# A change to a kernel

A Trainium2 kernel in Tile for eight cores. Each change is traced through the code before it is run; then its result is given, and at the end why.

## The inputs

From the reference program:

~~~python
D_MODEL = 1024
BATCH = 1
SEQ = 1024
DEPTH = 1
HEAD_DIM = D_MODEL // 16
CONV_HEADS = 6
POOL_GROUPS = 4
SGU_HEADS = 6
CONV_W = CONV_HEADS * HEAD_DIM
POOL_W = POOL_GROUPS * HEAD_DIM
SGU_W = SGU_HEADS * HEAD_DIM
D_MIX = CONV_W + POOL_W + SGU_W
D_IN = 3 * CONV_W + POOL_W + 2 * SGU_W
CONV_K = 3
POOL_WINDOWS = (2, 4, 8, 16)
CHUNK = 128
N_EXPERTS = 32
N_GROUPS = 4
EXPERTS_PER_GROUP = N_EXPERTS // N_GROUPS
TOP_K = 2
D_FF = D_MODEL // 2
ROW_BLOCK = 128
ADA_CHUNKS = 6
DEEPNORM_ALPHA = (2 * DEPTH) ** 0.25
DEEPNORM_BETA = (8 * DEPTH) ** -0.25
LN_EPS = 1e-5
kernel_name = "hybrid_conv_pool_sgu_grouped_moe_deepnorm"
_drawn_inputs = setup_float32
def setup_float32(seed: int = 0) -> dict:
    key = jax.random.key(0)
    ks = jax.random.split(key, 24)
    f32 = jnp.float32
    nrm = lambda k, shape, sc: jax.random.normal(k, shape, f32) * sc
    L, D = DEPTH, D_MODEL
    return {
        "x": nrm(ks[0], (BATCH, SEQ, D), 1.0),
        "c": nrm(ks[1], (BATCH, D), 1.0),
        "w_ada": nrm(ks[2], (L, D, ADA_CHUNKS * D), 0.5 * D ** -0.5),
        "b_ada": nrm(ks[3], (L, ADA_CHUNKS * D), 0.01),
        "w_in": nrm(ks[4], (L, D, D_IN), D ** -0.5),
        "conv_w": nrm(ks[5], (L, CONV_K, CONV_W), CONV_K ** -0.5),
        "conv_b": nrm(ks[6], (L, CONV_W), 0.01),
        "pool_w": nrm(ks[7], (L, POOL_GROUPS, HEAD_DIM, HEAD_DIM), HEAD_DIM ** -0.5),
        "pool_scale": 1.0 + nrm(ks[8], (L, POOL_W), 0.1),
        "sgu_ln_g": 1.0 + nrm(ks[9], (L, SGU_W), 0.01),
        "sgu_ln_b": nrm(ks[10], (L, SGU_W), 0.01),
        "sgu_w": nrm(ks[11], (L, SGU_HEADS, CHUNK, CHUNK), CHUNK ** -0.5),
        "sgu_b": 1.0 + nrm(ks[12], (L, SGU_HEADS, CHUNK), 0.01),
        "w_out": nrm(ks[13], (L, D_MIX, D), DEEPNORM_BETA * D_MIX ** -0.5),
        "ln1_g": 1.0 + nrm(ks[14], (L, D), 0.01),
        "ln1_b": nrm(ks[15], (L, D), 0.01),
        "w_router": nrm(ks[16], (D, N_EXPERTS), D ** -0.5),
        "b_router": nrm(ks[17], (N_EXPERTS,), 0.01),
        "w_gate": nrm(ks[18], (L, N_EXPERTS, D, D_FF), D ** -0.5),
        "w_up": nrm(ks[19], (L, N_EXPERTS, D, D_FF), D ** -0.5),
        "w_down": nrm(ks[20], (L, N_EXPERTS, D_FF, D), DEEPNORM_BETA * D_FF ** -0.5),
        "ln2_g": 1.0 + nrm(ks[21], (L, D), 0.01),
        "ln2_b": nrm(ks[22], (L, D), 0.01),
    }
def setup_float32(seed=0):
    import zlib
    import numpy as np
    out = dict(_drawn_inputs(seed))
    spreads = {}
    factors = {'b_ada': 3.76,
     'conv_b': 23.793,
     'pool_scale': 6.601,
     'sgu_ln_g': 23.529,
     'sgu_ln_b': 37.513,
     'sgu_b': 25.058,
     'ln1_g': 4.267,
     'ln1_b': 4.443,
     'b_router': 5.821,
     'ln2_g': 170.983,
     'ln2_b': 172.814}
    for name, (base, spread) in spreads.items():
        noise = np.random.default_rng([zlib.crc32(name.encode()), seed]).standard_normal(out[name].shape)
        drawn = base * np.exp(spread * noise) if base else spread * noise
        out[name] = __import__('jax').numpy.asarray(drawn.astype(out[name].dtype))
    for name, factor in factors.items():
        out[name] = (out[name] * factor).astype(out[name].dtype)
    return out
def setup_inputs():
    return {k: jnp.asarray(v).astype(jnp.bfloat16) for k, v in setup_float32(0).items()}
~~~

## The kernel

This version passes the check below. Parts that the changes do not touch are left out, as marked.

~~~python
import numpy as np
from concourse.libnrt import PhysicalAddress, get_dma_mask_from_physical, logical_to_physical_core_id
import concourse.bass as bass
from concourse import mybir
BF = mybir.dt.bfloat16
F16 = mybir.dt.float16
F32 = mybir.dt.float32
U32 = mybir.dt.uint32
I32 = mybir.dt.int32
ALU = mybir.AluOpType
ACTF = mybir.ActivationFunctionType
ALPHA = 2.0 ** 0.25
EPS = 1e-5
YS = 1.0 / 16
ALL = [list(range(8))]
# ... lines 16 to 24 left out
def kernel(tc, ins, outs):
    nc = tc.nc
    out = outs[0]
    V, S, G, PE, SP = nc.vector, nc.scalar, nc.gpsimd, nc.tensor, nc.sync
# ... lines 29 to 41 left out
    hd = nc.dram_tensor("hd", [1024, 1024], BF)
    yd = [nc.dram_tensor(f"yd{h}", [1152, 512], BF) for h in range(2)]
    pid = nc.partition_id()
    QB = 32
    SYNC = mybir.DependencyInfo(mybir.DependencyClass.Sync, mybir.DependencyReason.DATA)
    X = mybir.AxisListType.X
    with tc.sbuf_pool(name="wp", bufs=1) as wp, tc.sbuf_pool(name="cp", bufs=1) as cp:
        wall = wp.tile([128, 4, 12288], BF, name="wall")
# ... lines 50 to 52 left out
        idf = cp.tile([128, 128], F32, name="idf")
        idb = cp.tile([128, 128], BF, name="idb")
        tri = cp.tile([128, 128], BF, name="tri")
        trige = cp.tile([128, 128], BF, name="trige")
        onesb = cp.tile([128, 128], BF, name="onesb")
        onesf = cp.tile([128, 128], F32, name="onesf")
        iota1 = cp.tile([128, 128], BF, name="iota1")
# ... lines 60 to 64 left out
        pk = cp.tile([32, 128], BF, name="pk")
        pkaT = cp.tile([128, 16], F32, name="pkaT")
        pkT = cp.tile([128, 32], F32, name="pkT")
        xa = cp.tile([128, 1024], BF, name="xa")
        ada_all = cp.tile([128, 8, 6], F32, name="ada_all")
        adac = ada_all[:].rearrange("p a b -> p (a b)")
        A2 = cp.tile([128, 8], F32, name="A2")
        cols = cp.tile([128, 4, 8], BF, name="cols")
        B2 = cp.tile([128, 8], F32, name="B2")
        rbias = cp.tile([128, 32], F32, name="rbias")
        csb = cp.tile([128, 32], F32, name="csb")
        meta = cp.tile([128, 4], F32, name="meta")
        metaA = cp.tile([128, 8, 4], F32, name="metaA")
        lrow = [cp.tile([128, 1024], BF, name=f"lrow{i}") for i in range(4)]
        l1g, l1b, l2g, l2b = lrow
        g2bc = cp.tile([128, 1024], F32, name="g2bc")
        dmy = cp.tile([1, 8], F32, name="dmy")
        mp_cm = tc.sbuf_pool(name="mp", bufs=1)
        mp = mp_cm.__enter__()
        xhl = mp.tile([16, 1024], BF, name="xhl")
        wa = wall[:, 2, 0:6144].rearrange("p (k f) -> p k f", k=8)
# ... lines 86 to 88 left out
        wsn = mp.tile([128, 6, 128], BF, name="wsn")
        wsT = mp.tile([128, 6, 128], BF, name="wsT")
        pw = mp.tile([128, 2, 128], BF, name="pw")
# ... lines 92 to 94 left out
        wrf = mp.tile([128, 8, 32], BF, name="wrf")
        brr = mp.tile([1, 32], BF, name="brr")
        lnr = wall[0:1, 2, 6144:10240].rearrange("p (i f) -> p i f", i=4)
        wl = []
        def load(o, i, lag=3, after=None):
            d = SP.dma_start(out=o, in_=i)
            if after is not None:
                tc.add_manual_dep(d.ins, after.name, SYNC, reason="loads give way to an exchange")
            if len(wl) >= lag:
                tc.add_manual_dep(d.ins, wl[-lag].ins.name, SYNC, reason="load throttle")
            wl.append(d)
# ... lines 106 to 116 stand in the diff
            (tab[:], tab_d[bass.ds(pid, 1)].rearrange("o p f -> (o p) f")),
            (pk[0:8, :], ins["ln1_g"][0].rearrange("(r q) -> r q", q=128)),
            (pk[8:16, :], ins["ln1_b"][0].rearrange("(r q) -> r q", q=128)),
            (pk[16:25, :], ins["conv_w"][0].rearrange("k (r q) -> (k r) q", q=128)),
            (pk[25:28, :], ins["conv_b"][0].rearrange("(r q) -> r q", q=128)),
# ... lines 122 to 132 left out
        for c0, n in ((1792, 384), (1152, 256), (1408, 384), (384, 384), (768, 384), (0, 384)):
            for kh in range(2):
                ks = slice(4 * kh, 4 * kh + 4)
                dst = winA[:, ks, c0:c0 + n] if c0 < 1152 else winB[:, ks, c0 - 1152:c0 - 1152 + n]
# ... lines 137 to 142 left out
        for hf in range(2):
# ... lines 144 to 163 left out
        V.memset(mhalf[:], -0.5)
        dumpc = cp.tile([128, 1], F32, name="dumpc")
        i4 = cp.tile([128, 4], F32, name="i4")
        pcm = cp.tile([128, 1], F32, name="pcm")
        V.tensor_scalar(pcm[:], pcol[:], -128.0, None, ALU.add)
# ... lines 169 to 175 stand in the diff
            PE.transpose(pkps[:, 0:14], pka[0:14, :], idb[0:14, 0:14])
            V.tensor_copy(pkaT[:, 0:14], pkps[:, 0:14])
            csil = mp.tile([128, 8], F32, name="csil")
            c2 = mp.tile([128, 8, 2], BF, name="c2")
            S.activation(csil[:], pkaT[:, 0:8], ACTF.Silu)
            V.tensor_copy(c2[:, :, 0], csil[:])
# ... lines 182 to 190 stand in the diff
            V.tensor_add(ada_o[:], ada_t[:], adps[:, :, 1])
            with tc.collective(replica_groups=ALL, shared_outs=[ada_all[:]], sems=1, stream="a") as cc:
# ... lines 193 to 210 stand in the diff
                    return S.activation(t[:, k], xT[:, k, n0:144], ACTF.Identity, bias=adac[:, k:k + 1], scale=sc1[:, k:k + 1])
                return eng.tensor_scalar(t[:, k], xT[:, k, n0:144], sc1[:, k:k + 1], adac[:, k:k + 1], ALU.mult, ALU.add)
            for k, eng in enumerate((V, V, V, V, V, S, S, S)):
                hblk(eng, hT, k, 0)
            for k, eng in enumerate((V, V, V, S, S, S, G, G)):
                h_ins = hblk(eng, hf32, k, 16)
                if eng is S:
# ... lines 218 to 234 stand in the diff
                for k in range(8):
                    PE.matmul(dst, wcol(col, 128, k), hT[:, k, n0:n0 + n], start=(start and k == 0), stop=(stop and k == 7))
# ... lines 237 to 242 stand in the diff
            for k in range(8):
                PE.matmul(vps[:], hL[:, k], wcol(1792, 384, k), start=False, stop=(k == 7))
            pz = mp.tile([128, 2, 144], F32, name="pz")
            S.copy(pz[:], pps[:])
            vst = mp.tile([128, 6], F32, name="vst")
# ... lines 248 to 266 left out
            g1bc = mp.tile([128, 1024], F32, name="g1bc", tag="bigA")
            A2bc = mp.tile([128, 1024], F32, name="A2bc")
            B2bc = mp.tile([128, 1024], F32, name="B2bc")
            g1lo = mp.tile([128, 8], BF, name="g1lo")
            V.tensor_copy(cols[:, 0], adac[:, 16:24])
            V.tensor_sub(g1lo[:], adac[:, 16:24], cols[:, 0])
# ... lines 273 to 303 stand in the diff
            s8 = mp.tile([128, 144], F32, name="s8")
            s16 = mp.tile([128, 144], F32, name="s16")
            G.tensor_add(s2[:, :, 1:144], pz[:, :, 1:144], pz[:, :, 0:143])
            G.tensor_add(s4[:, :, 3:144], s2[:, :, 3:144], s2[:, :, 1:142])
            G.tensor_add(s8[:, 7:144], s4[:, 1, 7:144], s4[:, 1, 3:140])
# ... lines 309 to 311 left out
            G.tensor_scalar(plf[64:128, 0], s4[64:128, 0, 16:144], rcw[64:128, 0:1], None, ALU.mult)
            G.tensor_scalar(plf[0:64, 1], s8[0:64, 16:144], rcw[0:64, 1:2], None, ALU.mult)
            G.tensor_scalar(plf[64:128, 1], s16[64:128, 16:144], rcw[64:128, 1:2], None, ALU.mult)
            G.tensor_mul(plf[:, :, 0:16], plf[:, :, 0:16], cnt)
            plb = mp.tile([128, 2, 128], F16, name="plb")
# ... lines 317 to 338 stand in the diff
            cv = mp.tile([128, 3, 128], F32, name="cv", tag="vn")
            for b in range(3):
                w = lambda i: pkT[:, C_CW + 3 * i + b:C_CW + 3 * i + b + 1]
# ... lines 342 to 348 stand in the diff
                    PE.matmul(mps[:, b], onesb[0:1, :], sgb[:, h], start=True, stop=False)
                    PE.matmul(mps[:, b], vb[:, 128 * b:128 * b + 128], wsT[:, h], start=False, stop=False)
# ... lines 351 to 372 stand in the diff
                sl = slice(c0, c0 + n)
                for i, b in enumerate((5, 6, 7, 3, 4, 0, 1, 2)):
                    if b >= 5:
                        PE.matmul(ops_[:], yL[:, b - 5], wout[:, b, sl], start=(i == 0), stop=False)
                    PE.matmul(ops_[:], yT[:, b], wout[:, b, sl], start=False, stop=(i == 7))
                V.tensor_mul(r1[:, sl], ops_[:], g1bc[:, sl])
# ... lines 379 to 393 stand in the diff
            lgm = cp.tile([128, 32], F32, name="lgm")
            lg = cp.tile([128, 32], F32, name="lg")
            V.bn_aggr(ag1[:], st1[:].rearrange("p a b -> p (a b)"))
            G.tensor_scalar(rs1[:], ag1[:, 1:2], EPS, None, ALU.add)
# ... lines 398 to 448 stand in the diff
            gs = ep.tile([128, 8], F32, name="gs")
            V.memset(gs[:], -1.0)
            V.tensor_add(gs[:, 0:4], t8[:, :, 0], t8[:, :, 1])
            gm = ep.tile([128, 8], F32, name="gm")
            gi = ep.tile([128, 8], U32, name="gi")
# ... lines 454 to 469 left out
            V.reciprocal(sm[:], sm[:])
            V.tensor_scalar(meta[:, 2:4], tm[:, 0:2], sm[:], None, ALU.mult)
            with tc.collective(replica_groups=ALL, shared_outs=[metaA[:]], sems=1, stream="m") as cc:
                (recv,) = cc.sems
                inc = cc.remote_dma_broadcast_einops(metaA[:], meta[:], remote_sem=recv, repeat="R p f -> S p R f")
# ... lines 475 to 482 stand in the diff
            M = ep.tile([128, 8, 4], F32, name="M")
            Mb = ep.tile([128, 8, 4], BF, name="Mb")
            W = ep.tile([128, 8, 4], F32, name="W")
            bc4 = lambda i: metaA[:, :, i:i + 1].to_broadcast([128, 8, 4])
            V.tensor_tensor(a1[:], bc4(0), eb, ALU.is_equal)
            V.tensor_tensor(a2[:], bc4(1), eb, ALU.is_equal)
            V.tensor_add(Mb[:], a1[:], a2[:])
            V.tensor_copy(M[:], Mb[:])
            rkps = ps.tile([128, 8, 4], F32, name="rkps", tag="l")
# ... lines 492 to 520 stand in the diff
                    for m in range(2):
                        for f in range(2):
                            for k in range(8):
                                PE.matmul(gu[:, m, f], wslice(m * 4096 + k * 512 + (2 * fh + f) * 128, 128), XT[:, k], start=(k == 0), stop=(k == 7))
                                yield None
                    sg = ep.tile([128, 2, ns], F32, name="sg" + sfx, bufs=1 if sfx else 2)
# ... lines 527 to 536 stand in the diff
                    yps = ps.tile([ns, 512], F32, name="yps", tag="y", bufs=2)
                    for f in range(4):
                        PE.matmul(yps[:], aT[:, f], wslice(8192 + f * 1024 + 512 * hf, 512), start=(f == 0), stop=(f == 3))
                        yield
# ... lines 541 to 567 stand in the diff
                V.scalar_tensor_tensor(tok[:], isb[:, 1:2], ndump[0:ns], isb[:, 0:1], ALU.mult, ALU.add)
                last = V.tensor_scalar(six[:], tok[:], dumpc[0:ns], None, ALU.add)
                xg = ep.tile([ns, 1024], BF, name="xg" + sfx)
                G.indirect_dma_start(out=xg[:], out_offset=None, in_=hd[:, :],
# ... lines 572 to 605 stand in the diff
            nbe = ep.tile([128, 4], F32, name="nbe")
            cum = ep.tile([128, 5], F32, name="cum")
            V.tensor_scalar(thr[:], iota1[:, 0:nthr], float(QB), 128.0 - QB, ALU.mult, ALU.add)
            V.tensor_tensor(cmp_[:], tot[:].unsqueeze(2).to_broadcast([128, 4, nthr]), thr[:].unsqueeze(1).to_broadcast([128, 4, nthr]), ALU.is_gt)
            V.tensor_reduce(nbe[:], cmp_[:], X, ALU.add)
# ... lines 611 to 615 left out
            def overflow():
# ... lines 617 to 622 left out
                rkq = ep.tile([128, 8], F32, name="rkq")
                Wq = ep.tile([128, 8], F32, name="Wq")
# ... lines 625 to 636 left out
                V.tensor_scalar(rkq[:], rkq[:], offq[:], None, ALU.subtract)
                V.tensor_mul(sB[:], sA[:], i4[:])
                V.tensor_reduce(eq[:], sB[:], X, ALU.add)
                V.tensor_scalar(eqi[:], eq[:], 12288.0, None, ALU.mult)
# ... lines 641 to 684 stand in the diff
                (recv,) = cc.sems
                inc = cc.remote_dma_broadcast_einops(yall[:, hf], yd[hf][0:1024, :], remote_sem=recv, rearrange="R (S p) f -> S p R f")
                cc.wait_inc(recv, inc, acquire=[yall[:, hf]])
        with tc.psum_pool(name="pfin", bufs=1) as ps:
            st2 = ep.tile([128, 2, 6], F32, name="st2")
            sps = []
            for hf in range(2):
                sp_ = ps.tile([128, 512], F32, name="sps", bufs=2)
                sl = slice(512 * hf, 512 * hf + 512)
# ... lines 694 to 710 left out
            for hf in range(2):
                sl = slice(512 * hf, 512 * hf + 512)
# ... lines 713 to 715 left out
        def route(phys, logical, node):
            dst = logical_to_physical_core_id(logical - logical % 8, node, trn_type="TRN2")
            return PhysicalAddress.from_phys(dst), get_dma_mask_from_physical(phys, dst)
        with tc.collective(replica_groups=ALL, shared_outs=[oall[:, 0], oall[:, 1]], sems=2, stream="o") as cc:
            for arm in tc.SwitchCoreId([mybir.EngineType.Pool], n=256):
# ... lines 721 to 723 left out
                for hf in range(2):
                    cc.remote_dma(oall[:, hf, rank], ob[:, 512 * hf:512 * hf + 512], remote_sem=cc.sems[hf],
                                  pid=to.pnc, routing_id=to.rid, dma_engine_mask=mask)
                if rank == 0:
# ... lines 728 to 731 left out
                    for hf in range(2):
                        cc.wait_inc(cc.sems[hf], total, acquire=[oall[:, hf]])
        for hf in range(2):
            SP.dma_start(out=out[0].rearrange("(r p) f -> p r f", p=128)[:, :, 512 * hf:512 * hf + 512], in_=oall[:, hf])
        ep_cm.__exit__(None, None, None)
~~~

## The check

Each version is built for the chip and then run in the instruction-level simulator with its race detector on. The run must end, and the outputs must be finite and agree with the reference within bounds. A version can fail by a data race, a semaphore race, a deadlock, NaN or inf, wrong values, a read of memory that it has not written, or a refusal by the build. The simulator fills memory that was never written with NaN and refuses most reads of bytes that still belong to an earlier tile. Tile gives a tile its slot at its first write; tiles of one tag take their slots in the order in which the code first writes them, while other ready work may be reordered; a deadlock over slots is found when the kernel is built.

## Change 1, to the kernel above

~~~diff
--- before.py
+++ after.py
@@ -106,11 +106,12 @@
         SP.dma_start(out=pka[0:8, :], in_=ins["c"][0].rearrange("(r q) -> r q", q=128))
         SP.dma_start(out=pka[8:14, :], in_=ins["b_ada"][0].rearrange("(r q) -> r q", q=128))
         w_ada = ins["w_ada"][0].rearrange("(k p) f -> p k f", p=128)
+        xf = ins["x"][0]
         for a, b in ((0, 3), (3, 6), (6, 8)):
             load(wa[:, a:b], w_ada[:, a:b])
-        xf = ins["x"][0]
-        SP.dma_start(out=xa[:], in_=xf[bass.ds(pid * 128, 128), :])
-        SP.dma_start(out=xhl[:], in_=xf[bass.ds((pid * 128 + 1008) % 1024, 16), :])
+            if a == 0:
+                SP.dma_start(out=xa[:], in_=xf[bass.ds(pid * 128, 128), :])
+                SP.dma_start(out=xhl[:], in_=xf[bass.ds((pid * 128 + 1008) % 1024, 16), :])
         C_L1G, C_L1B, C_CW, C_CB, C_PS = 0, 8, 16, 25, 28
         V.memset(pw[:], 0.0)
         smalls = [
@@ -169,7 +170,7 @@
         V.tensor_scalar(dumpc[:], pcol[:], 1024.0, None, ALU.add)
         V.tensor_scalar(ndump[:], pcol[:], -1.0, -1024.0, ALU.mult, ALU.add)
         V.tensor_scalar(i4[:], iota1[:, 0:4], -1.0, None, ALU.add)
-        with tc.psum_pool(name="pmix", bufs=1) as ps:
+        with tc.manual_schedule(engines={mybir.EngineType.PE}), tc.psum_pool(name="pmix", bufs=1) as ps:
             def pt(shape, dt, nm):
                 return ps.tile(shape, dt, name=nm, tag="t", bufs=2)
             pkps = pt([128, 64], BF, "pkps")
@@ -182,9 +183,20 @@
             V.tensor_sub(c2[:, :, 1], csil[:], c2[:, :, 0])
             S.activation(dmy[:, 2:3], csil[0:1, 0:1], ACTF.Exp)
             adps = ps.tile([128, 6, 2], F32, name="adps", tag="a")
-            for k in range(8):
-                for j in range(6):
-                    PE.matmul(adps[:, j], wa[:, k, 128 * j:128 * j + 128], c2[:, k], start=(k == 0 and j == 0), stop=(k == 7 and j == 5))
+            def ada_mm(k0, k1):
+                for k in range(k0, k1):
+                    for j in range(6):
+                        PE.matmul(adps[:, j], wa[:, k, 128 * j:128 * j + 128], c2[:, k], start=(k == 0 and j == 0), stop=(k == 7 and j == 5))
+            ada_mm(0, 3)
+            xT = mp.tile([128, 8, 144], BF, name="xT", tag="dg")
+            for hf in range(2):
+                xps = pt([128, 4, 144], BF, "xps")
+                for k in range(4):
+                    kk = 4 * hf + k
+                    PE.transpose(xps[:, k, 0:16], xhl[:, 128 * kk:128 * kk + 128], idb[0:16, 0:16])
+                    PE.transpose(xps[:, k, 16:144], xa[:, 128 * kk:128 * kk + 128], idb[:])
+                V.tensor_copy(xT[:, 4 * hf:4 * hf + 4, :], xps[:])
+            ada_mm(3, 8)
             ada_o = mp.tile([128, 6], F32, name="ada_o")
             ada_t = mp.tile([128, 6], F32, name="ada_t")
             V.tensor_add(ada_t[:], adps[:, :, 0], pkaT[:, 8:14])
@@ -193,18 +205,10 @@
                 (recv,) = cc.sems
                 inc = cc.remote_dma_broadcast_einops(ada_all[:], ada_o[:], remote_sem=recv, repeat="R p f -> S p R f")
                 cc.wait_inc(recv, inc, acquire=[ada_all[:]])
-            xT = mp.tile([128, 8, 144], BF, name="xT", tag="dg")
-            for hf in range(2):
-                xps = pt([128, 4, 144], BF, "xps")
-                for k in range(4):
-                    kk = 4 * hf + k
-                    PE.transpose(xps[:, k, 0:16], xhl[:, 128 * kk:128 * kk + 128], idb[0:16, 0:16])
-                    PE.transpose(xps[:, k, 16:144], xa[:, 128 * kk:128 * kk + 128], idb[:])
-                V.tensor_copy(xT[:, 4 * hf:4 * hf + 4, :], xps[:])
             sc1 = mp.tile([128, 8], F32, name="sc1")
             hf32 = mp.tile([128, 8, 128], F32, name="hf32", tag="bigA")
             hT = mp.tile([128, 8, 144], F16, name="hT")
-            hL = mp.tile([128, 8, 128], BF, name="hL")
+            hL = mp.tile([128, 8, 128], BF, name="hL", tag="hL")
             V.tensor_scalar(sc1[:], adac[:, 8:16], 1.0, None, ALU.add)
             def hblk(eng, t, k, n0):
                 if eng is S:
@@ -218,17 +222,6 @@
                     h_act = h_ins
             V.tensor_sub(hL[:, 0:3], hf32[:, 0:3], hT[:, 0:3, 16:144])
             hl_last = V.tensor_sub(hL[:, 3:8], hf32[:, 3:8], hT[:, 3:8, 16:144])
-            pkps2 = pt([128, 64], BF, "pkps2")
-            PE.transpose(pkps2[:, 0:30], pk[0:30, :], idb[0:30, 0:30])
-            with tc.issue_after(hl_last.ins):
-                V.tensor_copy(pkT[:, 0:16], pkps2[:, 0:16])
-                V.tensor_scalar(pkT[:, 16:30], pkps2[:, 16:30], YS, None, ALU.mult)
-            wps = pt([128, 6, 128], BF, "wps")
-            for j in range(6):
-                PE.transpose(wps[:, j], wsn[:, j], idb[:])
-            with tc.issue_after(h_act.ins):
-                S.copy(wsT[:].rearrange("s h t -> s (h t)").rearrange("s (p j) -> s j p", j=6), wps[:])
-                V.tensor_mul(wsT[:], wsT[:], trige[:].unsqueeze(1).to_broadcast([128, 6, 128]))
             def wcol(col, n, k):
                 return winA[:, k, col:col + n] if col < 1152 else winB[:, k, col - 1152:col - 1152 + n]
             def zhi(dst, col, n0, n, start=True, stop=True):
@@ -237,6 +230,11 @@
             vps = ps.tile([128, 384], F32, name="vps", tag="z", bufs=3)
             for k in range(8):
                 PE.matmul(vps[:], hT[:, k, 16:144], wcol(1792, 384, k), start=(k == 0), stop=False)
+            pkps2 = pt([128, 64], BF, "pkps2")
+            PE.transpose(pkps2[:, 0:30], pk[0:30, :], idb[0:30, 0:30])
+            with tc.issue_after(hl_last.ins):
+                V.tensor_copy(pkT[:, 0:16], pkps2[:, 0:16])
+                V.tensor_scalar(pkT[:, 16:30], pkps2[:, 16:30], YS, None, ALU.mult)
             pps = ps.tile([128, 2, 144], F32, name="pps", tag="z", bufs=3)
             for b in range(2):
                 zhi(pps[:, b], 1152 + 128 * b, 0, 144)
@@ -273,31 +271,14 @@
             V.tensor_copy(cols[:, 1], A2[:])
             V.tensor_copy(cols[:, 2], B2[:])
             V.tensor_copy(cols[:, 3], adac[:, 40:48])
-            for i, dst in enumerate((g1bc, A2bc, B2bc)):
-                for hf in range(2):
-                    rps = pt([128, 4, 128], F32, "rps")
-                    for k in range(4):
-                        c = 4 * hf + k
-                        PE.matmul(rps[:, k], cols[:, i, c:c + 1].to_broadcast([128, 128]), idb[:], start=True, stop=(i > 0))
-                        if i == 0:
-                            PE.matmul(rps[:, k], g1lo[:, c:c + 1].to_broadcast([128, 128]), idb[:], start=False, stop=True)
-                    S.activation(dst[:, 512 * hf:512 * hf + 512], rps[:].rearrange("p a b -> p (a b)"), ACTF.Copy, scale=1.0 if i else 1.0 / YS)
-            wrp = mp.tile([128, 8, 32], F32, name="wrp", tag="tt")
-            wr32 = mp.tile([128, 8, 32], F32, name="wr32")
-            V.tensor_copy(wr32[:], wrf[:])
-            V.tensor_mul(wrp[:], wr32[:], A2[:].unsqueeze(2).to_broadcast([128, 8, 32]))
-            rsum = mp.tile([128, 2, 32], F32, name="rsum")
-            V.tensor_reduce(rsum[:, 1], wrp[:].rearrange("p k e -> p e k"), X, ALU.add)
-            G.tensor_mul(wr32[:], wr32[:], B2[:].unsqueeze(2).to_broadcast([128, 8, 32]))
-            V.tensor_reduce(rsum[:, 0], wr32[:].rearrange("p k e -> p e k"), X, ALU.add)
-            rbp = ps.tile([128, 2, 32], F32, name="rbp", tag="a")
-            PE.matmul(rbp[:].rearrange("p a b -> p (a b)"), onesf[:], rsum[:].rearrange("p a b -> p (a b)"), start=True, stop=False)
-            PE.matmul(rbp[:, 0], onesb[0:1, :], brr[:], start=False, stop=True)
-            V.tensor_copy(rbias[:], rbp[:, 0])
-            V.tensor_copy(csb[:], rbp[:, 1])
-            wrh = cp.tile([128, 2, 8, 32], BF, name="wrh")
-            V.tensor_copy(wrh[:, 0], wrp[:])
-            V.tensor_sub(wrh[:, 1], wrp[:], wrh[:, 0])
+            def row_form(i, dst, hf):
+                rps = pt([128, 4, 128], F32, "rps")
+                for k in range(4):
+                    c = 4 * hf + k
+                    PE.matmul(rps[:, k], cols[:, i, c:c + 1].to_broadcast([128, 128]), idb[:], start=True, stop=(i > 0))
+                    if i == 0:
+                        PE.matmul(rps[:, k], g1lo[:, c:c + 1].to_broadcast([128, 128]), idb[:], start=False, stop=True)
+                S.activation(dst[:, 512 * hf:512 * hf + 512], rps[:].rearrange("p a b -> p (a b)"), ACTF.Copy, scale=1.0 if i else 1.0 / YS)
             G.tensor_scalar(pz[:, :, 0:16], pz[:, :, 0:16], tab[:, 0:1], None, ALU.mult)
             s2 = mp.tile([128, 2, 144], F32, name="s2")
             s4 = mp.tile([128, 2, 144], F32, name="s4")
@@ -317,22 +298,36 @@
             G.tensor_sub(plb[:], plf[:], pz[:, :, 16:144])
             yT = mp.tile([128, 8, 128], F16, name="yT")
             yL = mp.tile([128, 3, 128], BF, name="yL")
+            wrp = mp.tile([128, 8, 32], F32, name="wrp", tag="tt")
+            wr32 = mp.tile([128, 8, 32], F32, name="wr32")
+            V.tensor_copy(wr32[:], wrf[:])
+            V.tensor_mul(wrp[:], wr32[:], A2[:].unsqueeze(2).to_broadcast([128, 8, 32]))
             ups = ps.tile([128, 3, 128], F32, name="ups", tag="z", bufs=3)
             for b in range(3):
+                row_form(*((0, g1bc, 0), (0, g1bc, 1), (1, A2bc, 0))[b])
                 zhi(ups[:, b], 1408 + 128 * b, 16, 128, stop=False)
                 for k in range(8):
                     PE.matmul(ups[:, b], wcol(1408 + 128 * b, 128, k), hL[:, k], start=False, stop=(k == 7))
             us = mp.tile([128, 3, 128], F32, name="us")
             ys = mp.tile([128, 3, 128], F32, name="ys")
             S.activation(us[:], ups[:], ACTF.Copy, scale=YS)
+            wps = pt([128, 6, 128], BF, "wps")
+            for j in range(6):
+                PE.transpose(wps[:, j], wsn[:, j], idb[:])
+            with tc.issue_after(h_act.ins):
+                S.copy(wsT[:].rearrange("s h t -> s (h t)").rearrange("s (p j) -> s j p", j=6), wps[:])
+                V.tensor_mul(wsT[:], wsT[:], trige[:].unsqueeze(1).to_broadcast([128, 6, 128]))
             gcps = ps.tile([128, 3, 144], F32, name="gcps", tag="z", bufs=3)
             for b in range(3):
                 zhi(gcps[:, b], 384 + 128 * b, 0, 144)
+            row_form(1, A2bc, 1)
             gcs = mp.tile([128, 3, 144], F32, name="gcs", tag="gcs")
             S.copy(gcs[:], gcps[:])
+            row_form(2, B2bc, 0)
             xcps = ps.tile([128, 3, 144], F32, name="xcps", tag="z", bufs=3)
             for b in range(3):
                 zhi(xcps[:, b], 768 + 128 * b, 0, 144)
+            row_form(2, B2bc, 1)
             tt = mp.tile([128, 3, 144], F32, name="tt", tag="tt")
             V.tensor_mul(tt[:], gcs[:], xcps[:])
             V.tensor_scalar(tt[:, :, 0:16], tt[:, :, 0:16], tab[:, 0:1], None, ALU.mult)
@@ -342,7 +337,15 @@
                 V.tensor_scalar(cv[:, b], tt[:, b, 16:144], w(2), pkT[:, C_CB + b:C_CB + b + 1], ALU.mult, ALU.add)
                 V.scalar_tensor_tensor(cv[:, b], tt[:, b, 15:143], w(1), cv[:, b], ALU.mult, ALU.add)
                 V.scalar_tensor_tensor(cv[:, b], tt[:, b, 14:142], w(0), cv[:, b], ALU.mult, ALU.add)
-            for hh in range(2):
+            rsum = mp.tile([128, 2, 32], F32, name="rsum")
+            V.tensor_reduce(rsum[:, 1], wrp[:].rearrange("p k e -> p e k"), X, ALU.add)
+            V.tensor_mul(wr32[:], wr32[:], B2[:].unsqueeze(2).to_broadcast([128, 8, 32]))
+            V.tensor_reduce(rsum[:, 0], wr32[:].rearrange("p k e -> p e k"), X, ALU.add)
+            wrh = cp.tile([128, 2, 8, 32], BF, name="wrh")
+            V.tensor_copy(wrh[:, 0], wrp[:])
+            V.tensor_sub(wrh[:, 1], wrp[:], wrh[:, 0])
+            gbps = ps.tile([128, 3, 128], F32, name="gbps", tag="z", bufs=3)
+            def sgu(hh):
                 mps = ps.tile([128, 3, 128], F32, name="mps", tag="m")
                 for b in range(3):
                     h = 2 * b + hh
@@ -351,22 +354,29 @@
                     PE.matmul(mps[:, b], vbl[:, 128 * b:128 * b + 128], wsT[:, h], start=False, stop=True)
                 sl = slice(64 * hh, 64 * hh + 64)
                 V.tensor_mul(ys[sl], us[sl], mps[sl])
-            S.copy(yT[:, 5:8], ys[:])
-            V.tensor_sub(yL[:], ys[:], yT[:, 5:8])
+            sgu(0)
+            zhi(gbps[:, 0], 0, 16, 128)
+            sgu(1)
+            zhi(gbps[:, 1], 128, 16, 128)
             plps = ps.tile([128, 2, 128], F32, name="plps", tag="m")
             for b in range(2):
                 PE.matmul(plps[:, b], pw[:, b], plb[:, b], start=True, stop=True)
             for b in range(2):
                 S.activation(yT[:, 3 + b], plps[:, b], ACTF.Copy, scale=pkT[:, C_PS + b:C_PS + b + 1])
-            gbps = ps.tile([128, 3, 128], F32, name="gbps", tag="z", bufs=3)
-            for b in range(3):
-                zhi(gbps[:, b], 128 * b, 16, 128)
+            rbp = ps.tile([128, 2, 32], F32, name="rbp", tag="a")
+            PE.matmul(rbp[:].rearrange("p a b -> p (a b)"), onesf[:], rsum[:].rearrange("p a b -> p (a b)"), start=True, stop=False)
+            PE.matmul(rbp[:, 0], onesb[0:1, :], brr[:], start=False, stop=True)
+            V.tensor_copy(rbias[:], rbp[:, 0])
+            V.tensor_copy(csb[:], rbp[:, 1])
+            zhi(gbps[:, 2], 256, 16, 128)
+            S.copy(yT[:, 5:8], ys[:])
+            V.tensor_sub(yL[:], ys[:], yT[:, 5:8])
             V.tensor_mul(yT[:, 0:3, :], cv[:], gbps[:])
             xh = cp.tile([128, 1024], F32, name="xh")
             r1 = mp.tile([128, 1024], F32, name="r1")
             h2b = cp.tile([128, 1024], BF, name="h2b")
             st1 = mp.tile([128, 4, 6], F32, name="st1")
-            xhT = wall[:, 3, 9216:11264].rearrange("p (h k t) -> p h k t", h=2, k=8)
+            rT = mp.tile([128, 8, 128], F16, name="rT", tag="hL")
             lps = ps.tile([128, 32], F32, name="lps", tag="l")
             for c0, n in ((0, 512), (512, 256), (768, 256)):
                 ops_ = ps.tile([128, n], F32, name="ops_", tag="z", bufs=3)
@@ -379,15 +389,15 @@
                 V.scalar_tensor_tensor(r1[:, sl], xa[:, sl], ALPHA, r1[:, sl], ALU.mult, ALU.add)
                 for q in range(c0, c0 + n, 256):
                     V.bn_stats(st1[:, q // 256], r1[:, q:q + 256])
-                ks = slice(c0 // 128, (c0 + n) // 128)
-                tps = pt([128, n // 128, 128], F32, "tps2")
-                for k in range(c0 // 128, (c0 + n) // 128):
-                    PE.transpose(tps[:, k - c0 // 128], r1[:, 128 * k:128 * k + 128], idf[:])
-                S.copy(xhT[:, 0, ks], tps[:])
-                V.tensor_sub(xhT[:, 1, ks], tps[:], xhT[:, 0, ks])
+            for k0, nk in ((0, 4), (4, 2), (6, 2)):
+                ks = slice(k0, k0 + nk)
+                tps = pt([128, nk, 128], F32, "tps2")
+                for k in range(k0, k0 + nk):
+                    PE.transpose(tps[:, k - k0], r1[:, 128 * k:128 * k + 128], idf[:])
+                S.copy(rT[:, ks], tps[:])
             for k in range(8):
-                for i, (a, b) in enumerate(((0, 0), (0, 1), (1, 0))):
-                    PE.matmul(lps[:], xhT[:, a, k], wrh[:, b, k], start=(k == 0 and i == 0), stop=(k == 7 and i == 2))
+                for i in range(2):
+                    PE.matmul(lps[:], rT[:, k], wrh[:, i, k], start=(k == 0 and i == 0), stop=(k == 7 and i == 1))
             ag1 = mp.tile([128, 2], F32, name="ag1")
             rs1 = mp.tile([128, 1], F32, name="rs1")
             nm1 = mp.tile([128, 1], F32, name="nm1")
@@ -398,51 +408,44 @@
             G.tensor_tensor(rs1[:], rs1[:], mhalf[:], ALU.pow)
             V.tensor_scalar(lgm[:], csb[:], ag1[:, 0:1], None, ALU.mult)
             V.tensor_sub(lgm[:], lps[:], lgm[:])
-            for hf in range(2):
+            G.tensor_scalar(nm1[:], ag1[:, 0:1], rs1[:], -1.0, ALU.mult, ALU.mult)
+            V.scalar_tensor_tensor(A2bc[:, 0:512], r1[:, 0:512], ag1[:, 0:1], A2bc[:, 0:512], ALU.subtract, ALU.mult)
+            V.scalar_tensor_tensor(lg[:], lgm[:], rs1[:], rbias[:], ALU.mult, ALU.add)
+            mx = cp.tile([128, 1], F32, name="mx")
+            V.tensor_reduce(mx[:], lg[:], X, ALU.max, negate=True)
+            V.scalar_tensor_tensor(h2b[:, 0:512], A2bc[:, 0:512], rs1[:], B2bc[:, 0:512], ALU.mult, ALU.add)
+            for hf in (1, 0):
                 sl = slice(512 * hf, 512 * hf + 512)
-                V.scalar_tensor_tensor(A2bc[:, sl], r1[:, sl], ag1[:, 0:1], A2bc[:, sl], ALU.subtract, ALU.mult)
-            lgi = V.scalar_tensor_tensor(lg[:], lgm[:], rs1[:], rbias[:], ALU.mult, ALU.add)
-            G.tensor_scalar(nm1[:], ag1[:, 0:1], rs1[:], -1.0, ALU.mult, ALU.mult)
-            for hf in range(2):
-                sl = slice(512 * hf, 512 * hf + 512)
-                V.scalar_tensor_tensor(h2b[:, sl], A2bc[:, sl], rs1[:], B2bc[:, sl], ALU.mult, ALU.add)
                 S.activation(xh[:, sl], r1[:, sl], ACTF.Identity, bias=nm1[:], scale=rs1[:])
-        def load_expert(e, after=None, early=None, n_early=0):
-            n = [0]
-            def gate():
-                n[0] += 1
-                return early if n[0] <= n_early else after
+            G.tensor_mul(A2bc[:, 512:1024], A2bc[:, 512:1024], xh[:, 512:1024])
+            G.tensor_add(h2b[:, 512:1024], A2bc[:, 512:1024], B2bc[:, 512:1024])
+        def load_expert(e, after=None, lag=3):
             for m, nm in enumerate(("w_gate", "w_up")):
                 wv = wall[:, e, 4096 * m:4096 * m + 4096].rearrange("p (k f) -> p k f", k=8)
                 sv = ins[nm][0, e].rearrange("(k p) f -> p k f", p=128)
                 for kh in range(2):
-                    load(wv[:, 4 * kh:4 * kh + 4], sv[:, 4 * kh:4 * kh + 4], after=gate())
+                    load(wv[:, 4 * kh:4 * kh + 4], sv[:, 4 * kh:4 * kh + 4], lag, after)
             wv = wall[:, e, 8192:12288].rearrange("p (k f) -> p k f", k=4)
             sv = ins["w_down"][0, e].rearrange("(k p) f -> p k f", p=128)
             for kh in range(2):
-                load(wv[:, 2 * kh:2 * kh + 2], sv[:, 2 * kh:2 * kh + 2], after=gate())
-        load_expert(0)
+                load(wv[:, 2 * kh:2 * kh + 2], sv[:, 2 * kh:2 * kh + 2], lag, after)
+        load_expert(0, lag=2)
         czero = cp.tile([128, 512], BF, name="czero")
         V.memset(czero[:], 0.0)
+        def zero_rows(h, after=None):
+            for r in range(0, 9, 3):
+                load(yd[h][128 * r:128 * r + 384, :].rearrange("(a p) f -> p a f", p=128),
+                     czero[:].unsqueeze(1).to_broadcast([128, 3, 512]), 2, after)
+        zero_rows(0)
         mp_cm.__exit__(None, None, None)
         ep_cm = tc.sbuf_pool(name="ep", bufs=1)
         ep = ep_cm.__enter__()
-        def send_rows(h):
-            rows = hd[:, :].rearrange("(r h p) f -> h r p f", r=8, h=2)[h]
-            with tc.collective(replica_groups=ALL, shared_outs=[rows], sems=1, stream=f"h{h}") as cc:
-                (recv,) = cc.sems
-                inc = cc.remote_dma_broadcast_einops(rows, h2b[64 * h:64 * h + 64], remote_sem=recv, repeat="R p f -> S R p f")
-                cc.wait_inc(recv, inc, acquire=[rows])
-            return cc.last_trigger.ins
-        send_rows(0)
         x1h = ep.tile([128, 1024], BF, name="x1h")
         x1l = ep.tile([128, 1024], BF, name="x1l")
         x1f = ep.tile([128, 1024], F32, name="x1f", tag="r2")
-        with tc.psum_pool(name="prt", bufs=1) as ps:
-            mx = ep.tile([128, 1], F32, name="mx")
+        with tc.manual_schedule(engines={mybir.EngineType.PE}), tc.psum_pool(name="prt", bufs=1) as ps:
             ee = ep.tile([128, 4, 8], F32, name="ee")
-            V.tensor_reduce(mx[:], lg[:], X, ALU.max, negate=True)
-            S.activation(ee[:].rearrange("p a b -> p (a b)"), lg[:], ACTF.Exp, bias=mx[:])
+            exp_i = S.activation(ee[:].rearrange("p a b -> p (a b)"), lg[:], ACTF.Exp, bias=mx[:])
             t8 = ep.tile([128, 4, 8], F32, name="t8")
             for g in range(4):
                 V.max(t8[:, g], ee[:, g])
@@ -475,8 +478,23 @@
                 cc.wait_inc(recv, inc, acquire=[metaA[:]])
             meta_sent = cc.last_trigger.ins
             with tc.issue_after(meta_sent):
-                rows_sent = send_rows(1)
+                with tc.collective(replica_groups=ALL, shared_outs=[hd[:, :]], sems=1, stream="h") as cc:
+                    (recv,) = cc.sems
+                    inc = cc.remote_dma_broadcast_einops(hd[:, :], h2b[:], remote_sem=recv, repeat="R p f -> S (R p) f")
+                    cc.wait_inc(recv, inc, acquire=[hd[:, :]])
             S.activation(dmy[:, 3:4], tm[0:1, 0:1], ACTF.Silu)
+            with tc.issue_after(exp_i.ins):
+                for hf in range(2):
+                    rps = ps.tile([128, 4, 128], F32, name="rps2", tag="t", bufs=2)
+                    for k in range(4):
+                        c = 4 * hf + k
+                        PE.matmul(rps[:, k], cols[:, 3, c:c + 1].to_broadcast([128, 128]), idb[:], start=True, stop=True)
+                    S.copy(g2bc[:, 512 * hf:512 * hf + 512], rps[:].rearrange("p a b -> p (a b)"))
+                for i in range(4):
+                    for hf in range(2):
+                        lps_ = ps.tile([128, 512], F32, name="lps_", tag="t", bufs=2)
+                        PE.matmul(lps_[:], onesb[0:1, :], lnr[:, i, 512 * hf:512 * hf + 512], start=True, stop=True)
+                        S.copy(lrow[i][:, 512 * hf:512 * hf + 512], lps_[:])
             eb = tab[:, 1:5].unsqueeze(1).to_broadcast([128, 8, 4])
             a1 = ep.tile([128, 8, 4], F32, name="a1")
             a2 = ep.tile([128, 8, 4], F32, name="a2")
@@ -492,29 +510,25 @@
             PE.matmul(rkps[:].rearrange("p a b -> p (a b)"), tri[:], Mb[:].rearrange("p a b -> p (a b)"), start=True, stop=False)
             for k in range(7):
                 PE.matmul(rkps[:, k + 1:8], onesb[:], Mb[:, k:k + 1].to_broadcast([128, 7 - k, 4]), start=False, stop=(k == 6))
-            totps = ps.tile([128, 4], F32, name="totps", tag="l2")
-            for k in range(8):
-                PE.matmul(totps[:], onesb[:], Mb[:, k], start=(k == 0), stop=(k == 7))
             V.tensor_mul(a1[:], a1[:], bc4(2))
             V.tensor_mul(a2[:], a2[:], bc4(3))
             V.tensor_add(W[:], a1[:], a2[:])
             rk = ep.tile([128, 8, 4], F32, name="rk")
             V.scalar_tensor_tensor(rk[:], rkps[:], 1.0, M[:], ALU.add, ALU.mult)
-            tot = ep.tile([128, 4], F32, name="tot")
-            S.copy(tot[:], totps[:])
-        with tc.psum_pool(name="pex", bufs=1) as ps:
+        with tc.manual_schedule(engines={mybir.EngineType.PE}), tc.psum_pool(name="pex", bufs=1) as ps:
             def mkR(nm):
                 t = ep.tile([128, 8, 4], F16, name=nm)
                 V.memset(t[:], 1.0)
                 V.scalar_tensor_tensor(t[:, :, 0], iota1[:, 0:8], 128.0, pcm[:].to_broadcast([128, 8]), ALU.mult, ALU.add)
                 return t
-            def gateup_gen(ns, xg, wslice, sfx=""):
+            def xpose(ns, xg, sfx=""):
                 xps = ps.tile([128, 8, ns], BF, name="xps2", tag="t", bufs=2)
                 for k in range(8):
                     PE.transpose(xps[:, k], xg[:, 128 * k:128 * k + 128], idb[0:ns, 0:ns])
                 XT = ep.tile([128, 8, ns], BF, name="XT" + sfx, bufs=1 if sfx else 2)
                 S.copy(XT[:, 0:4], xps[:, 0:4])
-                yield V.tensor_copy(XT[:, 4:8], xps[:, 4:8])
+                return XT, V.tensor_copy(XT[:, 4:8], xps[:, 4:8])
+            def gateup_gen(ns, XT, wslice, sfx=""):
                 aT = ep.tile([128, 4, ns], BF, name="aT" + sfx, bufs=1 if sfx else 2)
                 for fh in range(2):
                     gu = ps.tile([128, 2, 2, ns], F32, name="gu", tag="g", bufs=3)
@@ -527,10 +541,10 @@
                     S.activation(sg[:], gu[:, 0], ACTF.Silu)
                     V.tensor_mul(aT[:, 2 * fh:2 * fh + 2], sg[:], gu[:, 1])
                 yield aT
-            def gateup(*a):
-                for r in gateup_gen(*a):
-                    pass
-                return r
+            def run(gen, n=1000):
+                for _, r in zip(range(n), gen):
+                    if r is not None:
+                        return r
             def down_gen(ns, aT, wt, six, wslice):
                 for hf in range(2):
                     ysb = ep.tile([ns, 512], BF, name="ysb", bufs=6)
@@ -541,27 +555,22 @@
                     V.scalar_tensor_tensor(ysb[:], yps[:], wt[:], g2bc[0:ns, 512 * hf:512 * hf + 512], ALU.mult, ALU.mult)
                     G.indirect_dma_start(out=yd[hf][:, :], out_offset=bass.IndirectOffsetOnAxis(ap=six[:, 0:1], axis=0),
                                          in_=ysb[:], in_offset=None, compute_op=ALU.add)
-            def down(*a):
-                for _ in down_gen(*a):
-                    pass
-            def dispatch(ns, rke, We, R, sfx, warm=0):
+            def onehot(ns, rke, We, R, sfx, ng=0):
                 P = ep.tile([128, 8, ns], F16, name="P" + sfx)
+                for b in range(8):
+                    (G if b >= 8 - ng else V).tensor_scalar(P[:, b], iota1[:, 0:ns], rke[:, b:b + 1], None, ALU.is_equal)
+                V.tensor_copy(R[:, :, 2], We)
+                V.tensor_sub(R[:, :, 3], We, R[:, :, 2])
+                return P
+            def dispatch(ns, P, R, sfx):
                 ips = ps.tile([ns, 4], F32, name="ips", tag="i")
                 isb = ep.tile([ns, 4], F32, name="isb" + sfx)
                 tok = ep.tile([ns, 1], F32, name="tok" + sfx)
                 gix = ep.tile([ns, 1], U32, name="gix" + sfx)
                 six = ep.tile([ns, 1], U32, name="six" + sfx)
                 wt = ep.tile([ns, 1], F32, name="wt" + sfx)
-                V.tensor_copy(R[:, :, 2], We)
-                V.tensor_sub(R[:, :, 3], We, R[:, :, 2])
-                for b in range(8):
-                    (G if warm and b >= 6 else V).tensor_scalar(P[:, b], iota1[:, 0:ns], rke[:, b:b + 1], None, ALU.is_equal)
                 for b in range(8):
                     PE.matmul(ips[:], P[:, b], R[:, b], start=(b == 0), stop=(b == 7))
-                if warm:
-                    wm2 = ps.tile([128, 512], F32, name="wm2", tag="y", bufs=2)
-                    for _ in range(warm):
-                        PE.matmul(wm2[:], idb[:], P[:, 0:4].rearrange("p a b -> p (a b)"), start=True, stop=True)
                 gixi = V.tensor_copy(gix[:], ips[:, 0:1])
                 V.tensor_copy(isb[:], ips[:])
                 V.tensor_add(wt[:], isb[:, 2:3], isb[:, 3:4])
@@ -572,34 +581,22 @@
                                      in_offset=bass.IndirectOffsetOnAxis(ap=gix[:, 0:1], axis=0))
                 return xg, wt, six, last, gixi
             Rs = [mkR(f"R{i}") for i in range(5)]
-            blk = [dispatch(128, rk[:, :, e], W[:, :, e], Rs[e], f"s{e}", (1, 1)[e]) for e in range(2)]
-            with tc.issue_after(blk[0][4].ins):
-                for hf in range(2):
-                    rps = ps.tile([128, 4, 128], F32, name="rps2", tag="y", bufs=2)
-                    for k in range(4):
-                        c = 4 * hf + k
-                        PE.matmul(rps[:, k], cols[:, 3, c:c + 1].to_broadcast([128, 128]), idb[:], start=True, stop=True)
-                    S.copy(g2bc[:, 512 * hf:512 * hf + 512], rps[:].rearrange("p a b -> p (a b)"))
-            for i in range(4):
-                with tc.issue_after(blk[1][4].ins):
-                    for hf in range(2):
-                        lps_ = ps.tile([128, 512], F32, name="lps_", tag="y", bufs=2)
-                        PE.matmul(lps_[:], onesb[0:1, :], lnr[:, i, 512 * hf:512 * hf + 512], start=True, stop=True)
-                        S.copy(lrow[i][:, 512 * hf:512 * hf + 512], lps_[:])
-            load_expert(1, blk[0][4].ins, rows_sent, 2)
-            for hf in range(2):
-                for r in range(0, 9, 3):
-                    load(yd[hf][128 * r:128 * r + 384, :].rearrange("(a p) f -> p a f", p=128),
-                         czero[:].unsqueeze(1).to_broadcast([128, 3, 512]), after=blk[0][4].ins)
+            oh = lambda e: onehot(128, rk[:, :, e], W[:, :, e], Rs[e], f"s{e}", int(e == 0))
+            blk = [dispatch(128, oh(e), Rs[e], f"s{e}") for e in range(2)]
+            load_expert(1, blk[1][4].ins)
+            zero_rows(1, blk[1][4].ins)
             load_expert(2, blk[1][4].ins)
             load_expert(3, blk[1][4].ins)
             wst = lambda e: (lambda off, n: wflat[:, e * 12288 + off:e * 12288 + off + n])
             wdy = lambda er: (lambda off, n: wflat[:, bass.ds(er + off, n)])
-            g0 = gateup_gen(128, blk[0][0], wst(0))
-            with tc.issue_after(next(g0).ins):
-                blk += [dispatch(128, rk[:, :, e], W[:, :, e], Rs[e], f"s{e}") for e in (2, 3)]
-            for prev in g0:
-                pass
+            totps = ps.tile([128, 4], F32, name="totps", tag="i")
+            for k in range(8):
+                PE.matmul(totps[:], onesb[:], Mb[:, k], start=(k == 0), stop=(k == 7))
+            tot = ep.tile([128, 4], F32, name="tot")
+            S.copy(tot[:], totps[:])
+            wm2 = ps.tile([128, 512], F32, name="wm2", tag="y", bufs=2)
+            for _ in range(7):
+                PE.matmul(wm2[:], idb[:], h2b[:, 0:512], start=True, stop=True)
             nthr = (1024 - 128) // QB
             thr = ep.tile([128, nthr], F32, name="thr")
             cmp_ = ep.tile([128, 4, nthr], F32, name="cmp")
@@ -641,44 +638,55 @@
                 V.tensor_scalar(qv[:], qv[:], 1.0, None, ALU.add)
                 er = PE.value_load(eqi[0:1, 0:1], min_val=0, max_val=3 * 12288)
                 return rkq, Wq, er
+            wf = [wst(0), wst(1), wst(2), wst(3)]
+            XT, xt_copy = xpose(128, blk[0][0])
+            with tc.issue_after(xt_copy.ins):
+                Ps = [oh(2), oh(3)]
+            g = gateup_gen(128, XT, wf[0])
+            run(g, 32)
+            XT = xpose(128, blk[1][0])[0]
+            aT0 = run(g)
+            blk.append(dispatch(128, Ps[0], Rs[2], "s2"))
+            g = gateup_gen(128, XT, wf[1])
+            run(g, 32)
+            blk.append(dispatch(128, Ps[1], Rs[3], "s3"))
+            aT1 = run(g)
+            XT = xpose(128, blk[2][0])[0]
+            run(down_gen(128, aT0, blk[0][1], blk[0][2], wf[0]))
             rkq, Wq, er0 = overflow()
-            blk.append(dispatch(QB, rkq, Wq, Rs[4], "q"))
+            Pq = onehot(QB, rkq, Wq, Rs[4], "q")
             nov = ep.tile([128, 1], I32, name="nov")
             V.tensor_scalar(nov[:], cum[:, 4:5], -1.0, 0.0, ALU.add, ALU.max)
-            wf = [wst(0), wst(1), wst(2), wst(3), wdy(er0)]
-            nsl = [128, 128, 128, 128, QB]
+            wf.append(wdy(er0))
+            g = gateup_gen(128, XT, wf[2])
+            run(g, 32)
+            blk.append(dispatch(QB, Pq, Rs[4], "q"))
+            XT = xpose(128, blk[3][0])[0]
+            aT2 = run(g)
             with tc.issue_after(blk[4][3].ins):
                 V.scalar_tensor_tensor(x1f[:], xh[:], ALPHA, l1g[:], ALU.mult, ALU.mult)
                 V.scalar_tensor_tensor(x1f[:], l1b[:], ALPHA, x1f[:], ALU.mult, ALU.add)
                 V.tensor_copy(x1h[:], x1f[:])
                 V.tensor_sub(x1l[:], x1f[:], x1h[:])
-            for i in (1, 2):
-                aT = gateup(128, blk[i][0], wf[i])
-                down(128, prev, blk[i - 1][1], blk[i - 1][2], wf[i - 1])
-                prev = aT
-            g3 = gateup_gen(128, blk[3][0], wf[3])
-            gq = gateup_gen(QB, blk[4][0], wf[4], "q")
-            aTq = None
-            next(g3)
-            next(gq)
+            run(down_gen(128, aT1, blk[1][1], blk[1][2], wf[1]))
+            g3 = gateup_gen(128, XT, wf[3])
+            gq = gateup_gen(QB, xpose(QB, blk[4][0], "q")[0], wf[4], "q")
             for i in range(64):
                 next(g3)
                 if i % 2:
                     next(gq)
             aT3 = next(g3)
-            for _ in down_gen(128, prev, blk[2][1], blk[2][2], wf[2]):
-                for _ in range(3):
-                    next(gq)
-            while aTq is None:
-                aTq = next(gq)
-            down(128, aT3, blk[3][1], blk[3][2], wf[3])
-            down(QB, aTq, blk[4][1], blk[4][2], wf[4])
+            for _ in down_gen(128, aT2, blk[2][1], blk[2][2], wf[2]):
+                run(gq, 3)
+            aTq = run(gq)
+            run(down_gen(128, aT3, blk[3][1], blk[3][2], wf[3]))
+            run(down_gen(QB, aTq, blk[4][1], blk[4][2], wf[4]))
             nloop = nc.values_load(nov[0:1, 0:1], min_val=0, max_val=2048 // QB)
             with tc.For_i(0, nloop, 1):
                 rkl, Wl, erl = overflow()
-                xgl, wtl, sixl, _, _ = dispatch(QB, rkl, Wl, Rs[4], "q")
-                aTl = gateup(QB, xgl, wdy(erl), "q")
-                down(QB, aTl, wtl, sixl, wdy(erl))
+                xgl, wtl, sixl, _, _ = dispatch(QB, onehot(QB, rkl, Wl, Rs[4], "q"), Rs[4], "q")
+                aTl = run(gateup_gen(QB, xpose(QB, xgl, "q")[0], wdy(erl), "q"))
+                run(down_gen(QB, aTl, wtl, sixl, wdy(erl)))
         yall = ep.tile([128, 2, 8, 512], BF, name="yall")
         for hf in range(2):
             with tc.collective(replica_groups=ALL, shared_outs=[yall[:, hf]], sems=1, stream=f"y{hf}") as cc:
~~~

### Trace

**Step 1. Hunks in order.**
- `xa`, `xhl` loads move between `w_ada` pieces.
- pmix, prt and pex get `tc.manual_schedule` for PE.
- `ada_mm` is split around the `xps` transposes (PSUM tags "a", "t").
- `hL` gets tag "hL". `pkps2`, `wps` and the `row_form` pieces move later.
- `wrp` (tag "tt") is written before `ups` and read after `cv`.
- `rbp`, `gbps` and `sgu` are reordered.
- `rT` (F16, tag "hL") replaces `xhT`, giving two router products instead of three.
- Half of `h2b` moves to G. `mx` goes to `cp`. `load_expert` loses `early`, and `zero_rows` is new.
- One `hd` collective replaces two.
- `g2bc` and `lrow` are formed in prt. `totps` moves to pex tag "i".
- The expert pipeline is rewritten with `xpose`, `run`, `onehot` and `dispatch`.

**Step 2. PSUM banks.** pmix holds t 2, a 1, z 3, m 1, l 1, which is 8. prt visibly holds l 1 and t 2. pex holds t 2, g 3, y 2, i 1, which is 8. `rps` is 4*128*4 = 2048 B, and `gu` at ns=128 is also 2048 B, one bank each.

**Step 3. Does splitting `ada_mm` break accumulation?** `start=(k == 0 and j == 0)` clears bank "a" once. The transposes between k=2 and k=3 write tag "t" banks. The Trainium skill's PSUM page confines a clear to the written bank, so the partial sums survive. Each bf16 `xps` run has 16 or 128 elements, is even, and starts at 288k or 288k+32 bytes, so word pairs stay aligned.

**Step 4. Can the fixed PE order in pmix wait on itself through "t"?** The sequence is pkps, xps, xps, pkps2, rps(g1bc 0), rps(g1bc 1), rps(A2bc 0), wps, rps(A2bc 1), rps(B2bc 0), rps(B2bc 1), three tps2. From the third on, each needs all but one of the earlier ones released. Those readers are V or S copies of finished PE work: `pkaT`, `xT`, `pkT`, the `dst` activations, `wsT`, `rT`. `pkT` waits for `hl_last`, a V instruction fed by `hT` and `hf32`, neither of which needs a later PE instruction. No cycle here.

**Step 5. Tag "z", three slots.** The order is vps, pps, ups, gcps, xcps, gbps, ops_ three times. gcps and xcps take the slots of vps, whose readers are in unprinted lines, and pps, freed by `S.copy(pz[:], pps[:])`. gbps needs ups freed by `us`. The first ops_ needs gcps freed by `gcs`; the second needs xcps, read by the `tt` multiply; the third needs gbps, read by `yT`. The first ops_ already consumes `yT`. vps gets its `hL` matmuls with `start=False` after pps, in its own bank.

**Step 6. Does `wrp` deadlock against `tt`?** Both carry tag "tt" with one buffer. `wrp` is written first, and `V.tensor_mul(tt[:], gcs[:], xcps[:])` stands before `V.tensor_reduce(rsum[:, 1], wrp[:]...)`, `V.tensor_copy(wrh[:, 0], wrp[:])` and the subtraction. `tt` therefore cannot get its slot until three later-written V instructions run. Those need only `wrp`, `rsum` and `wrh`; none reads `tt`, `cv` or a PE result behind them. Manual scheduling names only PE, so V may take these ready reads ahead of the blocked multiply. First-write order, wrp then tt, is kept. The wait resolves, at some cost in time.

**Step 7. "hL" and "bigA".** `rT` is first written by `S.copy(rT[:, ks], tps[:])`, after `ops_`, which depends on ups, the last reader of `hL`. `hf32` and `rT` differ in tag. `g1bc` follows `hf32`, last visibly read by the `hL` subtractions. Sizes match at 2048 B for `hL` and `rT`.

**Step 8. Interleaved groups.** `gbps` groups b=0,1,2 each finish before the next `start=True` in that bank; sgu, plps and rbp use "m" and "a". `ups` groups likewise finish per b, with `row_form` in "t".

**Step 9. Is `rT` accurate enough and legal?** The stationary operand is F16 and the moving one BF; `PE.matmul(vps[:], hT[:, k, 16:144], wcol(...))` already pairs the same dtypes. Overflow: `r1` is of order units to tens, far below 65504. Precision falls from about 16 bits to 11. A relative error near 1.4e-4 on logits of size about 4 is about 6e-4. Over 1024 tokens perhaps one close choice could flip. Whether one flipped row exceeds the bounds is not settled by the print; this remains a small risk.

**Step 10. `h2b`.** The second half is A2bc * xh + B2bc, with xh = r1*rs1 + nm1 and nm1 = -mean*rs1. That equals the old formula. Every operand is in SBUF, legal for G. `A2bc` halves are disjoint between V and G. All 1024 columns are written before the send.

**Step 11. The `hd` collective.** `repeat="R p f -> S (R p) f"` gives 8*128 rows of 1024, matching `hd`. Sender R fills rows 128R onward, the same token order as before. The wait acquires `hd[:, :]`, and the gather reads `hd[:, :]`. `send_rows`, its two waits and `rows_sent` vanish together.

**Step 12. prt moves.** `lnr` lies in `wall[0:1, 2, 6144:10240]`. Its matmuls precede `load_expert(2)`, which overwrites it; Tile tracks that write-after-read. `cols` is in `cp`. Two "t" slots rotate through S copies queued after `exp_i`, and `rkps` comes later on PE.

**Step 13. `load` arguments.** `load(wv, sv, lag, after)` matches `load(o, i, lag=3, after=None)`. `zero_rows` covers 0–383, 384–767, 768–1151 of 1152 rows for each h, before the scatter-adds in code.

**Step 14. Generator counts.** `zip(range(n), gen)` stops on the range first, so `run(g, 32)` takes exactly 32 yields, the fh=0 matmuls. The next `run(g)` takes fh=1 and returns `aT`. For g3, 64 nexts yield None and `aT3 = next(g3)` is the 65th. gq takes 32 there; `down_gen` yields 8 times, so 24 more make 56. `run(gq)` takes the last 8 and returns `aTq`. No result is swallowed.

**Step 15. Slots of `aT`, `XT` and pex tags under fixed PE order.** `aT` has two buffers: aT2 needs aT0's down, traced before g2; aT3 needs aT1's down, traced before g3. `XT` 2 follows g0's end and XT 3 follows g1's end. "i" runs s0, s1, totps, s2, s3, q, each freed by V or S copies. "g": g3 and gq hold at most two open `gu` tiles, with a third slot for g3's fh=1; gq's fh=1 reuses a slot of g3 freed by its Silu and multiply. `wm2` rewrites an unread bank in PE order from written `h2b` and `idb`.

**Step 16. Order of registers and names.** `er0` comes from `overflow()` before `wf.append(wdy(er0))`, and gq uses `wf[4]` later. `tot` is written before `cmp_`. `Ps` waits on `xt_copy`, whose PE transposes precede ips s2. In the loop `onehot` runs before `dispatch`. Removed `gateup` and `down` have no printed caller left.

**Step 17. Forecast.** No printed line leads to a cycle, race or unwritten read. The riskiest new access is `tt` behind `wrp`, closed by `wrp`'s readers being V work independent of `tt`. The residual doubt is F16 routing precision. A pass is expected.

Verdict before the run: it passes the check (chance of passing: 80 in 100).

### Result

The version passed the check.

## Why change 1 passed

A near version read memory that it had not written, or went out of bounds:

~~~text
concourse.bass_interp.WorkerFailure: Worker process crashed during simulation: 1 (exit code 1), 2 (exit code 1), 3 (exit code 1), 4 (exit code 1), 5 (exit code 1), 6 (exit code 1), 7 (exit code 1), 8 (exit code 1)
Worker 1 raised RuntimeError: Attempt to read data for psum tensor gbps_605 (id: 18) accessed memory that's potentially conflicting with
- ups_428 (line 305, id: 8)
(The other workers' errors are in this exception's `raised`, and on stderr.)
~~~

From that version to this one:

~~~diff
--- before.py
+++ after.py
@@ -355,21 +355,21 @@
                 sl = slice(64 * hh, 64 * hh + 64)
                 V.tensor_mul(ys[sl], us[sl], mps[sl])
-            for b in range(3):
-                if b < 2:
-                    sgu(b)
-                else:
-                    S.copy(yT[:, 5:8], ys[:])
-                    V.tensor_sub(yL[:], ys[:], yT[:, 5:8])
-                    plps = ps.tile([128, 2, 128], F32, name="plps", tag="m")
-                    for b in range(2):
-                        PE.matmul(plps[:, b], pw[:, b], plb[:, b], start=True, stop=True)
-                    for b in range(2):
-                        S.activation(yT[:, 3 + b], plps[:, b], ACTF.Copy, scale=pkT[:, C_PS + b:C_PS + b + 1])
-                rbp = ps.tile([128, 2, 32], F32, name="rbp", tag="a")
-                PE.matmul(rbp[:].rearrange("p a b -> p (a b)"), onesf[:], rsum[:].rearrange("p a b -> p (a b)"), start=True, stop=False)
-                PE.matmul(rbp[:, 0], onesb[0:1, :], brr[:], start=False, stop=True)
-                V.tensor_copy(rbias[:], rbp[:, 0])
-                V.tensor_copy(csb[:], rbp[:, 1])
-                zhi(gbps[:, b], 128 * b, 16, 128)
+            sgu(0)
+            zhi(gbps[:, 0], 0, 16, 128)
+            sgu(1)
+            zhi(gbps[:, 1], 128, 16, 128)
+            plps = ps.tile([128, 2, 128], F32, name="plps", tag="m")
+            for b in range(2):
+                PE.matmul(plps[:, b], pw[:, b], plb[:, b], start=True, stop=True)
+            for b in range(2):
+                S.activation(yT[:, 3 + b], plps[:, b], ACTF.Copy, scale=pkT[:, C_PS + b:C_PS + b + 1])
+            rbp = ps.tile([128, 2, 32], F32, name="rbp", tag="a")
+            PE.matmul(rbp[:].rearrange("p a b -> p (a b)"), onesf[:], rsum[:].rearrange("p a b -> p (a b)"), start=True, stop=False)
+            PE.matmul(rbp[:, 0], onesb[0:1, :], brr[:], start=False, stop=True)
+            V.tensor_copy(rbias[:], rbp[:, 0])
+            V.tensor_copy(csb[:], rbp[:, 1])
+            zhi(gbps[:, 2], 256, 16, 128)
+            S.copy(yT[:, 5:8], ys[:])
+            V.tensor_sub(yL[:], ys[:], yT[:, 5:8])
             V.tensor_mul(yT[:, 0:3, :], cv[:], gbps[:])
             xh = cp.tile([128, 1024], F32, name="xh")
~~~

The place where the near version broke is the third block of `gbps`. `V.tensor_mul(yT[:, 0:3, :], cv[:], gbps[:])` reads all three blocks, so each must first be written under that name. Here they are: `zhi(gbps[:, 0], 0, 16, 128)`, `zhi(gbps[:, 1], 128, 16, 128)` and `zhi(gbps[:, 2], 256, 16, 128)`.

The near version wrote them through `zhi(gbps[:, b], 128 * b, 16, 128)` inside `for b in range(3)`. On the last trip its else arm ran `for b in range(2)` twice over the same name, which left b at 1. Block 1 was then written a second time and block 2 never.

The message names the result: a read of `gbps_605` over bytes that still belong to `ups_428`. Tag "z" has three slots, and by the message `gbps`, sixth in the order vps, pps, ups, gcps, xcps, gbps, took the slot of `ups`. The deciding rule, that bytes of an earlier tile may not be read until rewritten, comes from the simulator's stated check; the shadowing is plain Python. On a chip (not run), block 2 would likely supply the old `ups` numbers, silently wrong.

The unrolled form has no loop variable for the `plps` loops to overwrite, so their reuse of `b` is harmless.

The trace in hindsight. The forecast was right. Step 8 comes nearest: it takes "`gbps` groups b=0,1,2" as all present, which the three literal `zhi` calls support, and step 5 has `gbps` take the slot that `us` frees from `ups`. Neither asks whether every block that the multiply reads was written, so the real risk is closed only in part.

The result settles, for this check's inputs, step 9's doubt over F16 routing, which rested on an estimate, and step 6's `tt` behind `wrp`, which rested on V work being reordered. Step 5 admits that the readers of `vps` are left out; step 2 counts only the visible tags of prt.

To carry over. When a change interleaves blocks of other work into a loop that fills a PSUM tile, check that no inner loop reuses the outer index, and list the blocks actually written against the slice that the reader takes.
